# A change to a kernel

A Trainium2 kernel in raw Bass. Each change is traced through the code before it is run; then its result is given, and at the end why.

## The inputs

From the reference program:

~~~python
D_MODEL = 1024
BATCH = 1
SEQ = 256
DEPTH = 2
CTX_LEN = 256
GRID_W = 64
CONV_DIM = 512
CONV_K = 31
NA_HEADS = 8
HEAD_DIM = 64
NA_DIM = NA_HEADS * HEAD_DIM
NA_KH_MAX = 8
NA_KW = 16
ROPE_THETA = 10000.0
FFN_DIM = 2816
FFN_CONV_K = 3
N_BRANCH = 2
EPS = 1e-6
GLU_END = 2 * CONV_DIM
QKV_END = GLU_END + 3 * NA_DIM
IN_DIM = QKV_END + N_BRANCH * D_MODEL
N_MIXERS = 2
SB_HEADS = 16
SB_HEAD_DIM = D_MODEL // SB_HEADS
Q_BLOCK = 128
D_RNN = (D_MODEL * 5) // 4
LRU_BLOCKS = 10
LRU_BLOCK_W = D_RNN // LRU_BLOCKS
CONV_W = 4
LRU_C = 8.0
D_FF = ((8 * D_MODEL // 3 + 127) // 128) * 128
N_SUB = 3
MACARON_W = 0.5
N_SB_LAYERS = (DEPTH + 1) // 2
N_LRU_LAYERS = DEPTH // 2
_drawn_inputs = setup_inputs
def setup_inputs(seed=0):
    out = dict(first_inputs(seed))
    for name, value in second_inputs(seed + 1).items():
        if name != "x":
            out[name + "_2"] = value
    return out
def setup_inputs(seed=0):
    import zlib
    import numpy as np
    out = dict(_drawn_inputs(seed))
    spreads = {}
    factors = {'norm1_g': 8.0,
     'conv_dw_b': 6.096,
     'conv_ln_g': 8.0,
     'conv_ln_b': 8.0,
     'na_rpb': 8.0,
     'norm2_g': 5.443,
     'ffn_dw_b': 4.849,
     'lru_b_r_2': 7.524,
     'lru_b_i_2': 3.331,
     'final_norm_g_2': 2.803}
    for name, (base, spread) in spreads.items():
        noise = np.random.default_rng([zlib.crc32(name.encode()), seed]).standard_normal(out[name].shape)
        drawn = base * np.exp(spread * noise) if base else spread * noise
        out[name] = jnp.asarray(drawn.astype(out[name].dtype))
    for name, factor in factors.items():
        out[name] = (out[name] * factor).astype(out[name].dtype)
    return out
~~~

## The kernel

This version passes the check below. Parts that the changes do not touch are left out, as marked.

~~~python
from contextlib import ExitStack
from dataclasses import dataclass
import numpy as np
import concourse.bass as bass
from concourse import mybir
P = 128
D = 1024
T = 256
DC = D // P
GRID_W = 64
CONV_C, CONV_K = 4, 31
PAD = CONV_K // 2
UW = T + 2 * PAD + 2
HD = 64
NA_H, NA_C = 8, 4
SB_H = 16
FC = 22
FA = 12
RC = 10
LRU_SLAB = (3, 2)
LRU_PARTS = (range(0, 6), range(6, RC))
SLAB = 16 * P
CONV_SLAB = 10
CONV_AT = np.cumsum([0] + [CONV_SLAB] * 6 + [8] + [8, 3] * 4 + [8]).tolist() + [CONV_K * CONV_C]
ADDS = DC - 3
LN_AT = 6
HALF = SLAB // 2
EPS = 1e-6
N_MOD_A, N_MOD_B = 6 * D // 256, 9 * D // 256
N_MOD = 2 * N_MOD_A + 2 * N_MOD_B
N_FIRST = 8
N_DOUBLE = N_MOD_A + 9
SERIES = 10
# ... lines 34 to 38 left out
RADD = bass.bass_isa.ReduceOp.add
AXX = mybir.AxisListType.X
def param_columns():
    at, n = {}, 0
# ... lines 43 to 50 left out
        at[name] = (n, k)
        n += k
    return at, n
PCOL, NPARAM = param_columns()
TCOL = {"ident": (0, 128), "ones": (128, 128), "ntri": (256, 128), "nones": (384, 128), "cos": (512, 256),
# ... lines 56 to 75 left out
def build(nc, a):
# ... lines 77 to 81 left out
    def norm(x, kind, l, v, need, dest="h"):
# ... lines 83 to 102 left out
    def ffn_b(l, f, sub, mods=1):
# ... lines 104 to 136 left out
    of_kind, seen, before, n_h, n_bias, had_x = {}, {}, None, 0, 0, False
# ... lines 138 to 185 left out
    with ExitStack() as ctx:
        def sb(name, shape, dt=F32):
            return ctx.enter_context(nc.sbuf_tensor(name, shape, dt))
        def sem(name):
            return ctx.enter_context(nc.semaphore(name))
# ... lines 191 to 198 left out
        e_hi, e_lo = e_both[:, 0], e_both[:, 1]
        e_plain = nc.alloc_sbuf_tensor_at("e_plain", [P, 2, FC, T], F32, offset=e_at)
# ... lines 201 to 206 left out
        small = sb("small", [P, 8, RC])
        arena = sb("arena", [P, 11392])
        bias = sb("bias", [P, 2, 2, 256])
        idle = sb("idle", [P, T], F32R)
        masks = bias[:].rearrange("p a b c -> p (a b c)")[:, 0:NMASK]
        def view(at, *shape):
            n = int(np.prod(shape))
            v = arena[:, at:at + n]
# ... lines 215 to 219 left out
        dst = {"q": view(0, NA_C, T), "k": view(1024, NA_C, T), "kc": view(3072, NA_C, T),
               "v": view(2048, 2, 512), "vc": view(4096, 2, 512),
               "sbq": view(0, DC, T), "sbk": view(2048, DC, T), "sbv": view(4096, 2, D)}
        u_pad = view(5120, CONV_C, UW)
        cy = view(5120 + CONV_C * UW, CONV_C, T)
        free0 = 5120 + CONV_C * (UW + T)
        att_p = view(free0, 2, 2, 512)
        att_pt = view(free0 + 2048, 2, 4, T)
# ... lines 228 to 234 stand in the diff
        nrm = view(2048, 4, T)
        sb_z = view(6144, 2, 3, 384)
        l_gate, l_x, l_r = (view(RC * T * k, RC, T) for k in range(3))
        l_i, l_t = e_plain[:, 0, RC:2 * RC, :], e_plain[:, 1, RC:2 * RC, :]
        assert free0 + 4096 <= 11392 and 3 * RC * T <= 11392 and 6144 + 2304 <= 11392
        mod_first = [e_plain[:, e, DC * k:DC * (k + 1), :].rearrange("p a b -> p (a b)")
                     .rearrange("p (c k) -> p c k", c=2) for e in range(2) for k in range(2)] \
            + [view(9216, 2, D), modraw[:]]
        unused = res["x"][:, 0:4, :].rearrange("p a b -> p (a b)")
# ... lines 244 to 249 stand in the diff
        def pview(name, k):
            at, n = PCOL[name]
            return par[:, at:at + n].rearrange("p (c k) -> p c k", k=k)
        def table(name):
            at, n = TCOL[name]
            return tab[:, at:at + n]
        raw_in = [[sem(f"raw_in{p}{f}") for f in range(2)] for p in range(2)]
        hi_ready, lo_ready = sem("hi_ready"), sem("lo_ready")
        half_done = sem("half_done")
        setup_in = [sem(f"setup_in{k}") for k in range(4)]
        first_in = [sem(f"first_in{k}") for k in range(N_FIRST)]
        mod_in = [sem("mod_in0"), sem("mod_in1")]
        mod_done, mod_ctx_done = sem("mod_done"), sem("mod_ctx_done")
        vec_in = [sem(f"vec_in{k}") for k in range(3)]
        c_ready, masks_in, eps_set = sem("c_ready"), sem("masks_in"), sem("eps_set")
        dve_chain, act_chain = sem("dve_chain"), sem("act_chain")
        updated = sem("updated")
        sq_ready, sq_added, sum_ready, log_ready, std_ready = (
            sem(k) for k in ("sq_ready", "sq_added", "sum_ready", "log_ready", "std_ready"))
        norm_ready, hn_hi, hn_lo = sem("norm_ready"), sem("hn_hi"), sem("hn_lo")
        norm_out = sem("norm_out")
        glu_sig, glu_mul = sem("glu_sig"), sem("glu_mul")
        q_copied, r_copied, q_roped, v_copied = (sem(k) for k in ("q_copied", "r_copied", "q_roped", "v_copied"))
        conv_tap = sem("conv_tap")
        ln_sum, ln_centred, ln_sq, ln_var, ln_ms, ln_std = (sem(f"ln_{k}") for k in
# ... lines 275 to 281 stand in the diff
        up_lin, up_tap, up_silu, up_mul, up_hi, up_lo = (sem(f"up_{k}") for k in
                                                         ("lin", "tap", "silu", "mul", "hi", "lo"))
        upb_silu, upb_mul, upb_hi, upb_lo = (sem(f"upb_{k}") for k in ("silu", "mul", "hi", "lo"))
        st_z, st_ln, st_sp, st_r, st_v, st_w, st_o, st_hi, st_lo = (
            sem(f"st_{k}") for k in ("z", "ln", "sp", "r", "v", "w", "o", "hi", "lo"))
        lin_lin, lin_tap, lin_hi, lin_lo = (sem(f"lin_{k}") for k in ("lin", "tap", "hi", "lo"))
        lru_gates, lru_exp, lru_sq, lru_root, lru_y, lru_hi, lru_lo = (
            sem(f"lru_{k}") for k in ("gates", "exp", "sq", "root", "y", "hi", "lo"))
        stored, idle_set = sem("stored"), sem("idle_set")
        block = ctx.enter_context(nc.Block())
        def sweep(eng, s, body):
            n = s.bodies
# ... lines 294 to 301 left out
        def following(s, b, p, last):
            if p == 0:
                return s, b, 1
            if last:
                return (s.nxt, 0, 0) if s.nxt is not None else None
            return s, b + 1, 0
        def after_next(s, b, p, last):
            if last:
                return (s.nxt, 0, p) if s.nxt is not None else None
            return s, b + 1, p
        def prepare(split, s, b, p, last):
            split(following(s, b, p, last), 1)
            split(after_next(s, b, p, last), 0)
        def late(n):
            return after_next(n["before"], n["before"].bodies - 1, 1, True)
        def gate_chunks(b, p):
            at = sum(LRU_SLAB) * b + sum(LRU_SLAB[:p])
# ... lines 319 to 322 left out
        def wait_up(eng, s, value):
            if not isinstance(value, int) or value > 0:
                eng.wait_ge(s, value)
        @block.sync
        def _(sp):
# ... lines 328 to 350 left out
            for what, s in plan:
                if what == "norm" and s["kind"] == "fa":
                    sp.wait_ge(att_max, NA_H * n_attn)
# ... lines 354 to 383 left out
        def _(act):
            chain = [0]
            def link(ins):
                chain[0] += 1
                ins.then_inc(act_chain, 1)
                act.wait_ge(act_chain, chain[0])
            def split_hi(nx, f):
                if nx is None:
                    return
                s, b, p = nx
                g, w = s.g0 + 2 * b + p, s.width[p] // 2
                act.wait_ge(raw_in[p][f], 16 * (s.g0 // 2) + 16 + 16 * b)
                wait_up(act, half_done, 2 * g - 3 + f)
                nc.scalar.activation(w_hi[:, p, HALF * f:HALF * f + w], raw[:, p, HALF * f:HALF * f + w], ACT.Copy)\
                    .then_inc(hi_ready, 1)
# ... lines 399 to 404 left out
            nc.scalar.activation(small[:, 1, :], small[:, 0, :], ACT.Exp, scale=-1.0).then_inc(c_ready, 1)
            for g, f in ((0, 0), (0, 1), (1, 0)):
                split_hi((first, 0, g), f)
            def do_norm(n):
# ... lines 409 to 429 left out
                nc.scalar.activation(nrm[:, 1, :], nrm[:, 2, :], ACT.Exp, scale=-0.5).then_inc(std_ready, 1)
# ... lines 431 to 437 left out
            def do_glu(s):
                def body(b, is_first, last):
                    for p in range(2):
                        g, e = s.g0 + 2 * b + p, s.e0 + 2 * b + p
                        prepare(split_hi, s, b, p, last)
                        act.wait_ge(half_done, 2 * g + 2)
                        wait_up(act, glu_mul, e - 1)
                        nc.scalar.activation(scr[:, p, 0, :], pb[p][:, 1, 0:T], ACT.Sigmoid).then_inc(glu_sig, 1)
                sweep(act, s, body)
            def do_q(s):
                r = s.arg
                def body(b, is_first, last):
                    for p in range(2):
# ... lines 451 to 453 left out
                        act.wait_ge(half_done, 2 * g + 2)
# ... lines 455 to 457 left out
                        else:
                            o = dst[r["dst"]][:, j:j + 2, :]
                        nc.scalar.activation(o, pb[p][:, :, 0:T], ACT.Copy, scale=r["scale"])\
                            .then_inc(r_copied if r["rope"] else q_copied, 1)
                sweep(act, s, body)
            def do_v(s):
                def body(b, is_first, last):
                    for p in range(2):
                        g = s.g0 + 2 * b + p
                        j = 256 * (2 * b + p)
                        prepare(split_hi, s, b, p, last)
                        act.wait_ge(half_done, 2 * g + 2)
                        nc.scalar.activation(dst[s.arg["dst"]][:, :, j:j + 256], pb[p][:, :, 0:T], ACT.Copy)\
# ... lines 471 to 513 stand in the diff
                            act.wait_ge(ln_centred, 2 * i + k + 1)
                            nc.scalar.activation(ln_y[:, 2 * k:2 * k + 2, :], cy[:, 2 * k:2 * k + 2, :], ACT.Square)\
                                .then_inc(ln_sq, 1)
                    if h == LN_AT + 1:
                        act.wait_ge(ln_ms, i + 1)
                        link(nc.scalar.activation(ln_r[:, 2, :], ln_r[:, 0, :], ACT.Ln))
                        nc.scalar.activation(ln_r[:, 1, :], ln_r[:, 2, :], ACT.Exp, scale=-0.5).then_inc(ln_std, 1)
                for k in range(CONV_C):
                    act.wait_ge(ln_scaled, CONV_C * i + k + 1)
                    link(nc.scalar.activation(ln_y[:, k, :], cy[:, k, :], ACT.Silu, bias=pcol(f"ln_b{l}", k),
                                              scale=pcol(f"ln_g{l}", k)))
                    nc.scalar.activation(e_hi[:, k, :], ln_y[:, k, :], ACT.Copy).then_inc(ln_hi, 1)
                for f in range(4):
                    nc.scalar.activation(gates[:, :, 2 * f:2 * f + 2, :], gates[:, :, 2 * f:2 * f + 2, :],
                                         ACT.Sigmoid).then_inc(gm_sig, 1)
            def do_merge(s):
                def body(b, is_first, last):
                    for p in range(2):
                        prepare(split_hi, s, b, p, last)
                        for f in range(2):
                            k = 2 * (2 * b + p) + f
                            act.wait_ge(gm_sum, 2 * s.e0 + k + 1)
                            nc.scalar.activation(e_hi[:, 8 + k, :], scr2[:, 0, f, :], ACT.Copy).then_inc(gm_hi, 1)
# ... lines 537 to 558 left out
            def do_upa(s):
                l = s.arg["l"]
                taps, fb = pview(f"ffn_w{l}", 3), pview(f"ffn_b{l}", 1)
                def step(b, p, last, has_tail):
# ... lines 563 to 568 left out
                    act.wait_ge(half_done, 2 * g + 2)
                    wait_up(act, up_lo, e - 1)
                    nc.scalar.activation(scr[:, p, 0, :], pb[p][:, 0, 0:T], ACT.Identity,
                                         bias=fb[:, j, :], scale=taps[:, j, 1:2])
                    nc.scalar.activation(scr[:, p, 1, :], pb[p][:, 1, 0:T], ACT.Identity,
                                         bias=fb[:, FC + j, :], scale=taps[:, FC + j, 1:2]).then_inc(up_lin, 1)
                    if has_tail:
                        act.wait_ge(up_mul, e)
                        nc.scalar.activation(e_hi[:, j - 1, :], scr[:, 1 - p, 0, :], ACT.Copy).then_inc(up_hi, 1)
# ... lines 578 to 585 left out
                nc.scalar.activation(e_hi[:, FC - 1, :], scr[:, 1, 0, :], ACT.Copy).then_inc(up_hi, 1)
            def do_upb(s):
                def step(b, p, last, has_tail):
# ... lines 589 to 591 left out
                    if has_tail:
                        act.wait_ge(upb_mul, e)
                        nc.scalar.activation(e_hi[:, j - 1, :], scr[:, 1 - p, 1, :], ACT.Copy).then_inc(upb_hi, 1)
                    act.wait_ge(half_done, 2 * g + 2)
                    nc.scalar.activation(scr[:, p, 0, :], pb[p][:, 0, 0:T], ACT.Silu).then_inc(upb_silu, 1)
# ... lines 597 to 601 left out
                nc.scalar.activation(e_hi[:, FC - 1, :], scr[:, 1, 1, :], ACT.Copy).then_inc(upb_hi, 1)
            def do_stick(n):
                act.preload_act_table_set("natural_log_exp_and_others")
                for h in range(SB_H + 2):
                    if h < SB_H:
# ... lines 607 to 613 left out
                        nc.scalar.activation(w, w, ACT.Ln, bias=1.0).then_inc(st_ln, 1)
                    if 1 <= h <= SB_H:
                        k = h - 1
                        act.wait_ge(st_v, k + 1)
                        nc.scalar.activation(sb_z[:, k % 2, 2, :], sb_z[:, k % 2, 1, :], ACT.Exp).then_inc(st_w, 1)
                    if h >= 2:
# ... lines 620 to 622 left out
                        nc.scalar.activation(e_hi[r:r + HD, k // 2, :], ps_o[r:r + HD, k % 2, 0:T],
                                             ACT.Copy).then_inc(st_hi, 1)
            def do_lin(s):
                w = pview("lru_w", 4)
                def step(b, p, last, has_tail):
# ... lines 628 to 630 left out
                    act.wait_ge(half_done, 2 * g + 2)
                    nc.scalar.activation(l_gate[:, j, :], pb[p][:, 0, 0:T], ACT.Gelu_apprx_tanh)
                    nc.scalar.activation(l_x[:, j, :], pb[p][:, 1, 0:T], ACT.Identity,
                                         bias=pview("lru_b", 1)[:, j, :], scale=w[:, j, 3:4]).then_inc(lin_lin, 1)
# ... lines 635 to 686 left out
        def _(dve):
            chain = [0]
            def link(ins):
                chain[0] += 1
                ins.then_inc(dve_chain, 1)
                dve.wait_ge(dve_chain, chain[0])
            def split_lo(nx, f):
                if nx is None:
                    return
                s, b, p = nx
                g, w = s.g0 + 2 * b + p, s.width[p] // 2
                at = slice(HALF * f, HALF * f + w)
                dve.wait_ge(hi_ready, 2 * g + f + 1)
                nc.vector.tensor_tensor(w_lo[:, p, at], raw[:, p, HALF * f:HALF * f + w], w_hi[:, p, at].bitcast(F32),
                                        ALU.subtract).then_inc(lo_ready, 1)
# ... lines 702 to 711 left out
            def mods(s, b, p):
                if s is first and b == 0:
                    for m in range(2 + 3 * p, 5 + 3 * p):
                        columns(m, mod_first[m % 6], 0, 0, True)
                    if p == 1:
                        one_mod(s.m0, s.m0)
                    return
                if s.mods == 2:
                    one_mod(s.m0 + 2 * b + p, s.m0)
                if s.mods == 1:
                    one_mod(s.m0 + b, s.m0, (p,))
            def one_mod(m, m0, halves=(0, 1)):
                at = m if isinstance(m, int) else m0
# ... lines 725 to 754 left out
            nc.vector.memset(small[:, 0, :], EPS).then_inc(eps_set, 1)
# ... lines 756 to 779 left out
            def do_norm(n):
# ... lines 781 to 804 left out
                for k in range(DC):
                    dve.wait_ge(hn_hi, DC * n["ih"] + k + 1)
                    nc.vector.scalar_tensor_tensor(out=h_lo[:, k, :], in0=nsq[:, k, :], scalar=cols[:, 1, k:k + 1],
                                                   in1=h_hi[:, k, :].bitcast(F32), op0=ALU.add,
                                                   op1=ALU.subtract).then_inc(hn_lo, 1)
# ... lines 810 to 823 left out
            def conv_piece(l, k0, i):
                n0, n1 = CONV_AT[k0:k0 + 2]
                w = pview(f"conv_w{l}", CONV_K)
                base = conv_n * i
                if k0 == 0:
                    dve.wait_ge(glu_mul, 4 * (i + 1))
                for n in range(n0, n1):
                    t, j = n // CONV_C, n % CONV_C
                    o, u = cy[:, j, :], u_pad[:, j, t:t + T]
                    if t == 0:
                        ins = nc.vector.tensor_scalar(o, u, w[:, j, 0:1], pcol(f"conv_b{l}", j), ALU.mult, ALU.add)
                    else:
                        dve.wait_ge(conv_tap, base + n - CONV_C + 1)
                        ins = nc.vector.scalar_tensor_tensor(out=o, in0=u, scalar=w[:, j, t:t + 1], in1=o,
                                                             op0=ALU.mult, op1=ALU.add)
                    ins.then_inc(conv_tap, 1)
            conv_i = [0]
            def do_q(s):
                r = s.arg
                def body(b, is_first, last):
                    for p in range(2):
                        j = 2 * (2 * b + p)
                        prepare(split_lo, s, b, p, last)
                        if r["rope"]:
# ... lines 848 to 853 left out
                            nc.vector.tensor_tensor(o, o, q_sw, ALU.add).then_inc(q_roped, 1)
# ... lines 855 to 858 left out
            def do_v(s):
                def body(b, is_first, last):
                    for p in range(2):
                        prepare(split_lo, s, b, p, last)
                        if s.arg["conv"]:
                            conv_piece(s.arg["conv"][0], s.arg["conv"][1] + p, conv_i[0])
                        mods(s, b, p)
                sweep(dve, s, body)
                if s.arg["conv"]:
                    conv_i[0] += 1
            def do_gate(s):
                n_ = s.arg
                i, l, is_ctx = n_["i"], n_["l"], n_["ctx"]
                a0, keys, width = NA_H * i, 256 if is_ctx else 512, CONV_C * P
# ... lines 873 to 912 stand in the diff
                        link(nc.vector.tensor_scalar(ln_r[:, 4, :], ps_o[:, 0, T:2 * T], 1.0 / width, None, ALU.mult))
                        mean = ln_r[:, 4:5, :].broadcast_to([P, 2, T])
                        for k in range(2):
                            nc.vector.tensor_tensor(cy[:, 2 * k:2 * k + 2, :], cy[:, 2 * k:2 * k + 2, :], mean,
                                                    ALU.subtract).then_inc(ln_centred, 1)
                    if h == LN_AT + 1:
                        dve.wait_ge(ln_var, i + 1)
                        nc.vector.tensor_scalar(ln_r[:, 0, :], ps_o[:, 1, T:2 * T], 1.0 / width, EPS, ALU.mult, ALU.add)\
                            .then_inc(ln_ms, 1)
                    if h == LN_AT + 2:
                        dve.wait_ge(ln_std, i + 1)
                        dve.wait_ge(ln_centred, 2 * (i + 1))
                        newton_rsqrt(ln_r[:, 0, :], ln_r[:, 1, :], ln_r[:, 2, :], ln_r[:, 3, :])
# ... lines 926 to 933 stand in the diff
                        .then_inc(ln_lo, 1)
            def do_merge(s):
                def body(b, is_first, last):
                    for p in range(2):
                        j = 2 * b + p
                        g = s.g0 + j
                        prepare(split_lo, s, b, p, last)
                        for f in range(2):
                            k = 2 * j + f
                            dve.wait_ge(half_done, 2 * g + f + 1)
                            dve.wait_ge(gm_sig, s.e0 + j + 1)
                            wait_up(dve, gm_hi, 2 * s.e0 + k - 1)
                            nc.vector.tensor_tensor(scr[:, f, :, :], pb[p][:, f, :].rearrange("p (c t) -> p c t", c=2),
                                                    gates[:, :, k, :], ALU.mult).then_inc(gm_mul, 1)
# ... lines 948 to 950 left out
                        for f in range(2):
                            k = 2 * j + f
                            dve.wait_ge(gm_hi, 2 * s.e0 + k + 1)
                            nc.vector.tensor_tensor(e_lo[:, 8 + k, :], scr2[:, 0, f, :], e_hi[:, 8 + k, :].bitcast(F32),
                                                    ALU.subtract).then_inc(gm_lo, 1)
                        mods(s, b, p)
                sweep(dve, s, body)
            def gate_columns(r, x0):
                half = r.get("half")
# ... lines 960 to 963 left out
            def add_squares(s, k):
                dve.wait_ge(sq_ready, DC * s.norm_i + k + 1)
                wait_up(dve, sq_added, ADDS * s.fused_i + k - 1)
                nc.vector.tensor_tensor(nsq[:, 0, :], nsq[:, 0, :], nsq[:, k, :], ALU.add).then_inc(sq_added, 1)
            def do_out(s):
# ... lines 969 to 971 left out
                def body(b, is_first, last):
                    for p in range(2):
# ... lines 974 to 984 left out
                        dve.wait_ge(half_done, 2 * g + 2)
                        for q in range(2):
                            k = 2 * (2 * b + p) + q
                            nc.vector.scalar_tensor_tensor(out=x[:, k, :], in0=pb[p][:, q, 0:T],
                                                           scalar=cols[:, 2, k:k + 1], in1=x[:, k, :],
                                                           op0=ALU.mult, op1=ALU.add).then_inc(updated, 1)
                        mods(s, b, p)
                sweep(dve, s, body)
            def do_down(s):
# ... lines 994 to 997 left out
                gate = cols[:, 2, :].unsqueeze(2)
                def body(b, is_first, last):
                    for p in range(2):
# ... lines 1001 to 1007 left out
                        dve.wait_ge(half_done, 2 * (s.g0 + j) + 2)
# ... lines 1009 to 1099 left out
            def do_lin(s):
# ... lines 1101 to 1105 left out
                def step(b, p, last, has_tail):
# ... lines 1107 to 1109 left out
                    for k in range(1, 4):
                        if k > 1:
                            dve.wait_ge(lin_tap, 3 * j + k - 1)
                        nc.vector.scalar_tensor_tensor(out=l_x[:, j, k:T], in0=pb[p][:, 1, 0:T - k],
                                                       scalar=w[:, j, 3 - k:4 - k], in1=l_x[:, j, k:T],
                                                       op0=ALU.mult, op1=ALU.add).then_inc(lin_tap, 1)
# ... lines 1116 to 1124 left out
            def lru_square(j):
                dve.wait_ge(lru_exp, j + 1)
                link(nc.vector.tensor_tensor(l_x[:, j, :], l_r[:, j, :], l_r[:, j, :], ALU.mult))
                nc.vector.scalar_tensor_tensor(out=l_t[:, j, :], in0=l_x[:, j, :], scalar=1.0, in1=l_t[:, j, :],
                                               op0=ALU.add, op1=ALU.mult).then_inc(lru_sq, 1)
            def lru_scan(f):
                part = LRU_PARTS[f]
                at = slice(part.start, part.stop)
                dve.wait_ge(lru_root, f + 1)
                link(nc.vector.tensor_tensor(l_i[:, at, :], l_i[:, at, :], l_t[:, at, :], ALU.mult))
                for j in part:
                    ins = nc.vector.tensor_tensor_scan(l_x[:, j, :], l_r[:, j, :], l_i[:, j, :], 0.0,
# ... lines 1137 to 1175 left out
        def _(pe):
# ... lines 1177 to 1186 left out
            def freed(s, b, p):
                j = 2 * b + p
                return {"glu": lambda: (glu_mul, s.e0 + j + 1), "q": lambda: (q_copied, s.e0 + j + 1),
                        "qr": lambda: (r_copied, s.e0 + j + 1), "v": lambda: (v_copied, s.e0 + j + 1),
                        "gate": lambda: (gate_copied, s.e0 + j + 1), "merge": lambda: (gm_mul, 2 * (s.e0 + j + 1)),
                        "out": lambda: (updated, s.x0 + 2 * j + 2), "down": lambda: (updated, s.x0 + j + 1),
                        "upa": lambda: (up_tap, 4 * (s.e0 + j + 1)), "upb": lambda: (upb_mul, s.e0 + j + 1),
                        "lin": lambda: (lin_tap, 3 * (j + 1)), "lgate": lambda: (lru_gates, gate_chunks(b, p).stop)}[s.kind]()
            def chunks(s, b, p, f):
# ... lines 1196 to 1198 left out
                if s.kind == "out":
                    at = 8 if s.arg["kind"] == "a" else 0
                    return [(e_hi[:, at + k, :], e_lo[:, at + k, :]) for k in range(DC)]
                if s.kind == "down":
                    at, n = FA if part == 1 else 0, s.kc // 2
# ... lines 1204 to 1222 left out
            for what, s in plan:
                if what == "slabs":
                    gm_done[id(s)] = 2 * had.get("merge", 0)
                    up_done[id(s)] = had.get("upa" if isinstance(s.arg, dict) and s.arg.get("kind") == "a" else "upb",
                                             0) - FC
                    had[s.kind] = s.e0 + 2 * s.bodies
                    prior[id(s)] = before
                    before = s
            def free_banks(s, b, p, is_first):
                if not is_first:
# ... lines 1233 to 1239 stand in the diff
                if s.kind == "v":
                    for k in range(4 * f, 4 * f + 4):
                        for t in range(2):
                            x = [h[:, k, t * P:(t + 1) * P] for h in (h_hi, h_lo)]
                            w = [v[:, p, 256 * k:256 * (k + 1)] for v in (w_hi, w_lo)]
                            ins = mm3(pb[p][:, t, 0:256], x, w, k == 0, k == DC - 1)
                else:
                    xs = chunks(s, b, p, f)
                    n, one = len(xs), s.kind == "down"
                    for k, x in enumerate(xs):
                        if is_first and p == 0 and f == 0:
                            if s.kind == "merge" and k == 4:
                                pe.wait_ge(att_lo, NA_H * (s.e0 // 4 + 1))
                            if s.kind == "out" and s.arg["kind"] == "a":
                                pe.wait_ge(gm_lo, gm_done[id(s)] - DC + k + 1)
                        if s is after_lru and is_first and p == 0:
                            pe.wait_ge(lru_lo, n * f + k + 1)
                        c = HALF * f + P * k
                        if s.kind == "merge":
                            o, start, stop = pb[p][:, f, T * (k // 4):T * (k // 4 + 1)], k % 4 == 0, k % 4 == 3
# ... lines 1260 to 1266 stand in the diff
                        ins = mm3(o, (w_hi[:, p, c:c + P], w_lo[:, p, c:c + P]), x, start, stop)
                ins.then_inc(half_done, 1)
            def slab_after_norm(s):
                ih = s.after["ih"]
                pe.wait_ge(lo_ready, 2 * s.g0 + 2)
                for k in range(DC):
                    pe.wait_ge(hn_hi, DC * ih + k + 1)
                    for f in range(2):
                        c = HALF * f + P * k
                        nc.tensor.matmul(pb[0][:, f, 0:T], w_hi[:, 0, c:c + P], h_hi[:, k, :], start=k == 0, stop=False)
                        nc.tensor.matmul(pb[0][:, f, 0:T], w_lo[:, 0, c:c + P], h_hi[:, k, :], start=False, stop=False)
                for k in range(DC):
                    pe.wait_ge(hn_lo, DC * ih + k + 1)
                    for f in range(2):
                        c = HALF * f + P * k
                        ins = nc.tensor.matmul(pb[0][:, f, 0:T], w_hi[:, 0, c:c + P], h_lo[:, k, :], start=False,
                                               stop=k == DC - 1)
                        if k == DC - 1:
                            ins.then_inc(half_done, 1)
# ... lines 1286 to 1296 left out
            def do_norm(n):
                if n["fused"]:
# ... lines 1299 to 1301 left out
                    ins = sum_squares(n["i"], DC - 1, False, True)
                else:
                    for k in range(DC):
                        ins = sum_squares(n["i"], k, k == 0, k == DC - 1)
                ins.then_inc(sum_ready, 1)
                if n["dest"] != "y":
                    for k in range(IDLE_MM):
                        nc.tensor.matmul(ps_o[:, 1, 0:T], idle[:, 0:P], idle[:], start=True, stop=True)
            def do_gate(s):
                n_ = s.arg
                i, is_ctx, a0 = n_["i"], n_["ctx"], NA_H * n_["i"]
                nk = 2 if is_ctx else 4
                pe.wait_ge(q_copied, n_["had"]["q"])
                if not is_ctx:
# ... lines 1316 to 1343 stand in the diff
                        for k in range(CONV_C):
                            ins = nc.tensor.matmul(ps_o[:, 0, T:2 * T], ones, cy[:, k, :], start=k == 0,
                                                   stop=k == CONV_C - 1)
                        ins.then_inc(ln_sum, 1)
                    if h == LN_AT + 1:
                        for k in range(CONV_C):
                            pe.wait_ge(ln_sq, 2 * i + k // 2 + 1)
# ... lines 1351 to 1369 stand in the diff
                for h in range(SB_H + 2):
                    if h < SB_H:
                        wait_up(pe, st_sp, 3 * (h - 1))
                        c, r = h // 2, HD * (h % 2)
                        q, k_ = dst["sbq"][r:r + HD, c, :], dst["sbk"][r:r + HD, c, :]
                        nc.tensor.matmul(pb[0][:, h % 2, 0:256], k_[:, 0:P], q, start=True, stop=True)
                        nc.tensor.matmul(pb[0][:, h % 2, 256:384], k_[:, P:T], q[:, P:T], start=True, stop=True)\
                            .then_inc(st_z, 1)
                    if 1 <= h <= SB_H:
# ... lines 1379 to 1381 left out
                        w, o = sb_z[:, k % 2, 0, :], pb[1][:, k % 2, :]
                        nc.tensor.matmul(o[:, 256:384], table("ntri"), w[:, 256:384], start=True, stop=True)
                        nc.tensor.matmul(o[:, 0:128], table("ntri"), w[:, 0:128], start=True, stop=True)
# ... lines 1385 to 1423 left out
def _tables():
    t = np.zeros((P, NTAB), np.float32)
    def put(name, v):
        at, n = TCOL[name]
# ... lines 1428 to 1433 left out
    half = HD // 2
# ... lines 1435 to 1448 left out
    row, col = t // GRID_W, t % GRID_W
# ... lines 1450 to 1455 left out
def arrays_of(i):
    a = {"x": _fmajor(i["x"][0]), "ctx": _fmajor(i["ctx"][0])}
    par = np.zeros((P, NPARAM), np.float32)
    def put(name, v):
        at, n = PCOL[name]
        par[:, at:at + n] = v
    mod, bias = [], []
# ... lines 1463 to 1503 left out
    for p, at in enumerate((slice(0, LRU_SLAB[0]), slice(LRU_SLAB[0], None))):
# ... lines 1505 to 1527 left out
~~~

## The check

Each version is built for the chip and then run in the instruction-level simulator with its race detector on. The run must end, and the outputs must be finite and agree with the reference within bounds. A version can fail by a data race, a semaphore race, a deadlock, NaN or inf, wrong values, a read of memory that it has not written, or a refusal by the build. The simulator fills memory that was never written with NaN and refuses most reads of bytes that still belong to an earlier tile.

## Change 1, to the kernel above

~~~diff
--- before.py
+++ after.py
@@ -228,7 +228,6 @@
         gates = e_plain[:, :, 8:16, :]
         ln_y = e_plain[:, 0, 16:20, :]
         ln_r = e_plain[:, 1, 16:21, :]
-        diag = e_plain[:, 0, 20:22, :].rearrange("p a (t q) -> p a t q", t=2)
         scr = view(free0, 2, 2, T)
         scr2 = view(free0 + 1024, 2, 2, T)
         nsq = view(0, DC, T)
@@ -244,6 +243,7 @@
         pb = [ctx.enter_context(nc.psum_tensor(f"bank_pair{k}", [P, 2, 512], F32)) for k in range(2)]
         ps_t = ctx.enter_context(nc.psum_tensor("ps_t", [P, 2, 512], F32))
         ps_o = ctx.enter_context(nc.psum_tensor("ps_o", [P, 2, 512], F32))
+        ps_gate, ps_s = pb
         def pcol(name, k=0, n=1):
             at = PCOL[name][0] + k
             return par[:, at:at + n]
@@ -275,7 +275,7 @@
                                                             ("sum", "centred", "sq", "var", "ms", "std"))
         ln_scaled, ln_hi, ln_lo = sem("ln_scaled"), sem("ln_hi"), sem("ln_lo")
         bias_in = [sem("bias_in0"), sem("bias_in1")]
-        att_s, att_max, att_exp, att_diag = sem("att_s"), sem("att_max"), sem("att_exp"), sem("att_diag")
+        att_s, att_cc, att_max, att_exp, att_inv, att_norm = (sem(f"att_{k}") for k in ("s", "cc", "max", "exp", "inv", "norm"))
         att_t, att_tc, att_o, att_hi, att_lo = (sem(f"att_{k}") for k in ("t", "tc", "o", "hi", "lo"))
         gate_copied = sem("gate_copied")
         gm_sig, gm_mul, gm_sum, gm_hi, gm_lo = (sem(f"gm_{k}") for k in ("sig", "mul", "sum", "hi", "lo"))
@@ -471,43 +471,64 @@
                             .then_inc(v_copied, 1)
                 sweep(act, s, body)
             def load_bias(l, hd):
-                nc.scalar.dma_start(bias[:, hd % 2, :, :], a["rel_bias"][l, hd]).then_inc(bias_in[hd % 2], 16)
+                c, t = hd // 2, hd % 2
+                nc.scalar.dma_start(bias[:, t, :, :], a["rel_bias"][l, 2 * c:2 * c + 2, :, t, :]
+                                    .rearrange("h p k -> p h k")).then_inc(bias_in[t], 16)
             def do_gate(s):
                 n = s.arg
                 i, l, is_ctx = n["i"], n["l"], n["ctx"]
                 a0, keys = NA_H * i, 256 if is_ctx else 512
                 act.preload_act_table_set("natural_log_exp_and_others")
+                def gate_copy(j):
+                    act.wait_ge(half_done, 2 * (s.g0 + j) + 2)
+                    nc.scalar.activation(gates[:, :, j, :], ps_gate[:, j % 2, :].rearrange("p (c t) -> p c t", c=2),
+                                         ACT.Copy).then_inc(gate_copied, 1)
                 if not is_ctx:
                     wait_up(act, att_max, a0)
                     load_bias(l, 0)
                     load_bias(l, 1)
                 for h in range(NA_H + 2):
                     if h < NA_H:
+                        if not is_ctx:
+                            act.wait_ge(att_s, a0 + h + 1)
+                            wait_up(act, att_t, a0 + h - 1)
+                            nc.scalar.activation(att_p[:, h % 2, :, 256:512],
+                                                 ps_s[:, 1, :].rearrange("p (h k) -> p h k", h=2), ACT.Copy)\
+                                .then_inc(att_cc, 1)
+                    if 1 <= h <= NA_H:
+                        gate_copy(h - 1)
+                    if h < NA_H:
+                        at = (h // 2, h % 2, h // 2 == s.bodies - 1)
+                        split_hi(following(s, *at), 1)
                         act.wait_ge(att_max, a0 + h + 1)
                         if not is_ctx and h + 2 < NA_H:
                             load_bias(l, h + 2)
+                        if is_ctx:
+                            wait_up(act, att_t, a0 + h - 1)
                         for t in range(2):
-                            ins = nc.scalar.activation(att_p[:, h % 2, t, 0:keys], att_p[:, h % 2, t, 0:keys], ACT.Exp,
+                            scores = ps_s[:, t, 0:keys] if is_ctx else att_p[:, h % 2, t, :]
+                            ins = nc.scalar.activation(att_p[:, h % 2, t, 0:keys], scores, ACT.Exp,
                                                        bias=small[:, 4 + h % 2, t:t + 1],
                                                        accum_out=small[:, 6 + h % 2, t:t + 1])
                         ins.then_inc(att_exp, 1)
+                        split_hi(after_next(s, *at), 0)
+                        act.wait_ge(att_inv, a0 + h + 1)
+                        for t in range(2):
+                            ins = nc.scalar.activation(att_p[:, h % 2, t, 0:keys], att_p[:, h % 2, t, 0:keys], ACT.Copy,
+                                                       scale=small[:, 6 + h % 2, 2 + t:3 + t])
+                        ins.then_inc(att_norm, 1)
                     if 1 <= h <= NA_H:
-                        j, k = h - 1, h - 1
-                        prepare(split_hi, s, j // 2, j % 2, j // 2 == s.bodies - 1)
+                        k = h - 1
                         act.wait_ge(att_t, a0 + k + 1)
                         wait_up(act, att_o, a0 + k - 1)
                         nk = keys // P
                         nc.scalar.activation(
                             att_pt[:, k % 2, 0:nk, :].rearrange("p k (t q) -> p t k q", t=2),
                             ps_t[:, :, 0:keys].rearrange("p t (k q) -> p t k q", q=P), ACT.Copy).then_inc(att_tc, 1)
-                        act.wait_ge(half_done, 2 * (s.g0 + j) + 2)
-                        nc.scalar.activation(gates[:, :, j, :], pb[j % 2][:, 0, :].rearrange("p (c t) -> p c t", c=2),
-                                             ACT.Copy).then_inc(gate_copied, 1)
                     if h >= 2:
-                        k = h - 2
-                        r = HD * (k % 2)
-                        act.wait_ge(att_o, a0 + k + 1)
-                        nc.scalar.activation(e_hi[r:r + HD, CONV_C + k // 2, :], ps_o[r:r + HD, k % 2, 0:T],
+                        c, t = (h - 2) // 2, (h - 2) % 2
+                        act.wait_ge(att_o, a0 + h - 1)
+                        nc.scalar.activation(e_hi[:, CONV_C + c, P * t:P * (t + 1)], ps_o[:, t, 0:P],
                                              ACT.Copy).then_inc(att_hi, 1)
                     if h == LN_AT:
                         for k in range(2):
@@ -873,40 +894,35 @@
                 for h in range(NA_H + 2):
                     if h < NA_H:
                         dve.wait_ge(att_s, a0 + h + 1)
-                        wait_up(dve, att_t, a0 + h - 1)
-                        for t in range(2):
-                            if not is_ctx:
-                                if t == 0:
-                                    dve.wait_ge(bias_in[h % 2], 16 * (NA_H // 2 * n_["n_bias"] + h // 2 + 1))
-                                nc.vector.tensor_tensor(att_p[:, h % 2, t, 0:256], pb[t][:, 1, 0:256],
-                                                        bias[:, h % 2, t, :], ALU.add)
-                            ins = nc.vector.tensor_copy(att_p[:, h % 2, t, keys - 256:keys],
-                                                        pb[t][:, 1, keys - 256:keys])
-                        link(ins)
-                        link(nc.vector.tensor_reduce(small[:, 4 + h % 2, 2:4], att_p[:, h % 2, :, 0:keys], AXX, ALU.max))
+                        if is_ctx:
+                            scores = ps_s[:, :, 0:keys]
+                        else:
+                            wait_up(dve, att_t, a0 + h - 1)
+                            dve.wait_ge(bias_in[h % 2], 16 * (NA_H // 2 * n_["n_bias"] + h // 2 + 1))
+                            link(nc.vector.tensor_tensor(att_p[:, h % 2, :, 0:256],
+                                                         ps_s[:, 0, :].rearrange("p (h k) -> p h k", h=2),
+                                                         bias[:, h % 2, :, :], ALU.add))
+                            scores = att_p[:, h % 2, :, :]
+                            dve.wait_ge(att_cc, NA_H * n_["n_bias"] + h + 1)
+                        link(nc.vector.tensor_reduce(small[:, 4 + h % 2, 2:4], scores, AXX, ALU.max))
                         nc.vector.tensor_scalar(small[:, 4 + h % 2, 0:2], small[:, 4 + h % 2, 2:4], -1.0, None,
                                                 ALU.mult).then_inc(att_max, 1)
                     if h < LN_AT:
                         conv_piece(l, max(2 * h + 5, 6), i)
-                    if 1 <= h <= NA_H:
-                        j = h - 1
-                        prepare(split_lo, s, j // 2, j % 2, j // 2 == s.bodies - 1)
                     if h < NA_H:
+                        at = (h // 2, h % 2, h // 2 == s.bodies - 1)
+                        split_lo(following(s, *at), 1)
                         dve.wait_ge(att_exp, a0 + h + 1)
-                        link(nc.vector.reciprocal(small[:, 6 + h % 2, 2:4], small[:, 6 + h % 2, 0:2]))
-                        for t in range(2):
-                            ins = nc.vector.tensor_scalar(diag[:, h % 2, t, :], table("ident"),
-                                                          small[:, 6 + h % 2, 2 + t:3 + t], None, ALU.mult)
-                        ins.then_inc(att_diag, 1)
+                        nc.vector.reciprocal(small[:, 6 + h % 2, 2:4], small[:, 6 + h % 2, 0:2]).then_inc(att_inv, 1)
+                        split_lo(after_next(s, *at), 0)
                     if 1 <= h < LN_AT:
                         conv_piece(l, 2 * h + 6, i)
                     if h >= 2:
-                        k = h - 2
-                        r = HD * (k % 2)
-                        dve.wait_ge(att_hi, a0 + k + 1)
-                        nc.vector.tensor_tensor(e_lo[r:r + HD, CONV_C + k // 2, :], ps_o[r:r + HD, k % 2, 0:T],
-                                                e_hi[r:r + HD, CONV_C + k // 2, :].bitcast(F32), ALU.subtract)\
-                            .then_inc(att_lo, 1)
+                        c, t = (h - 2) // 2, (h - 2) % 2
+                        at = slice(P * t, P * (t + 1))
+                        dve.wait_ge(att_hi, a0 + h - 1)
+                        nc.vector.tensor_tensor(e_lo[:, CONV_C + c, at], ps_o[:, t, 0:P],
+                                                e_hi[:, CONV_C + c, at].bitcast(F32), ALU.subtract).then_inc(att_lo, 1)
                     if h == LN_AT:
                         dve.wait_ge(ln_sum, i + 1)
                         dve.wait_ge(conv_tap, conv_n * (i + 1))
@@ -926,8 +942,8 @@
                         for k in range(CONV_C):
                             nc.vector.tensor_tensor(cy[:, k, :], cy[:, k, :], ln_r[:, 3, :], ALU.mult)\
                                 .then_inc(ln_scaled, 1)
-                    if 1 <= h <= 2 * s.bodies:
-                        mods(s, (h - 1) // 2, (h - 1) % 2)
+                    if h < NA_H:
+                        mods(s, h // 2, h % 2)
                 for k in range(CONV_C):
                     dve.wait_ge(ln_hi, CONV_C * i + k + 1)
                     nc.vector.tensor_tensor(e_lo[:, k, :], ln_y[:, k, :], e_hi[:, k, :].bitcast(F32), ALU.subtract)\
@@ -1233,7 +1249,7 @@
                     pe.wait_ge(*freed(s, b - 1, p))
                 elif prior[id(s)] is not None:
                     q = prior[id(s)]
-                    pe.wait_ge(*freed(q, q.bodies - 1, p))
+                    pe.wait_ge(*freed(q, q.bodies - 1, 1 if q.kind == "gate" else p))
             def half(s, b, p, f, is_first):
                 g = s.g0 + 2 * b + p
                 pe.wait_ge(lo_ready, 2 * g + f + 1)
@@ -1260,7 +1276,7 @@
                         elif s.kind == "lgate":
                             o, start, stop = gate_sum(p, f, k), True, True
                         elif s.kind == "gate":
-                            o, start, stop = pb[p][:, 0, T * f:T * (f + 1)], k == 0, k == n - 1
+                            o, start, stop = ps_gate[:, p, T * f:T * (f + 1)], k == 0, k == n - 1
                         else:
                             o = pb[p][:, 0 if one else f, 0:T]
                             start, stop = k == 0 and not (one and f), k == n - 1 and not (one and not f)
@@ -1316,28 +1332,30 @@
                     pe.wait_ge(q_roped, n_["had"]["qr"])
                 pe.wait_ge(v_copied, n_["had"]["v"])
                 for h in range(NA_H + 2):
-                    j, k1, k2 = h - 1, h - 1, h - 2
-                    slab = 1 <= h <= NA_H
                     if h < NA_H:
-                        wait_up(pe, att_max, a0 + h)
-                        c, r = h // 2, HD * (h % 2)
-                        for t in range(2):
-                            q = dst["q"][r:r + HD, c, t * P:(t + 1) * P]
-                            keys = [dst["kc"]] if is_ctx else [dst["k"], dst["kc"]]
-                            for n_k, k_ in enumerate(keys):
-                                ins = nc.tensor.matmul(pb[t][:, 1, T * n_k:T * (n_k + 1)], q, k_[r:r + HD, c, :],
-                                                       start=True, stop=True)
+                        wait_up(pe, att_exp if is_ctx else att_max, a0 + h)
+                        c, t = h // 2, h % 2
+                        if is_ctx:
+                            parts = [(0, "kc", ps_s[:, 0, 0:T]), (1, "kc", ps_s[:, 1, 0:T])]
+                        else:
+                            parts = [(hd, name, ps_s[:, int(name == "kc"), T * hd:T * (hd + 1)])
+                                     for hd, name in ((0, "k"), (1, "kc"), (1, "k"), (0, "kc"))]
+                        for hd, name, o in parts:
+                            r = HD * hd
+                            ins = nc.tensor.matmul(o, dst["q"][r:r + HD, c, t * P:(t + 1) * P],
+                                                   dst[name][r:r + HD, c, :], start=True, stop=True)
                         ins.then_inc(att_s, 1)
-                    if slab:
-                        free_banks(s, j // 2, j % 2, j < 2)
-                        half(s, j // 2, j % 2, 0, j < 2)
-                        pe.wait_ge(att_diag, a0 + k1 + 1)
-                        wait_up(pe, att_tc, a0 + k1)
-                        for t in range(2):
+                        if h >= 2:
+                            free_banks(s, h // 2, h % 2, False)
+                        half(s, h // 2, h % 2, 0, h < 2)
+                    if 1 <= h <= NA_H:
+                        k = h - 1
+                        pe.wait_ge(att_norm, a0 + k + 1)
+                        wait_up(pe, att_tc, a0 + k)
+                        for hd in range(2):
                             for q in range(nk):
-                                ins = nc.tensor.matmul(ps_t[:, t, q * P:(q + 1) * P],
-                                                       att_p[:, k1 % 2, t, q * P:(q + 1) * P], diag[:, k1 % 2, t, :],
-                                                       start=True, stop=True)
+                                ins = nc.tensor.transpose(ps_t[:, hd, q * P:(q + 1) * P],
+                                                          att_p[:, k % 2, hd, q * P:(q + 1) * P], table("ident"))
                         ins.then_inc(att_t, 1)
                     if h == LN_AT:
                         pe.wait_ge(conv_tap, CONV_C * CONV_K * (i + 1))
@@ -1351,19 +1369,21 @@
                             ins = nc.tensor.matmul(ps_o[:, 1, T:2 * T], ones, ln_y[:, k, :], start=k == 0,
                                                    stop=k == CONV_C - 1)
                         ins.then_inc(ln_var, 1)
-                    if slab:
-                        half(s, j // 2, j % 2, 1, j < 2)
+                    if h < NA_H:
+                        half(s, h // 2, h % 2, 1, h < 2)
                     if h >= 2:
-                        c, r = k2 // 2, HD * (k2 % 2)
-                        pe.wait_ge(att_tc, a0 + k2 + 1)
-                        wait_up(pe, att_lo, a0 + k2 - 1)
+                        c, t = (h - 2) // 2, (h - 2) % 2
+                        pe.wait_ge(att_tc, a0 + h - 1)
+                        wait_up(pe, att_lo, a0 + h - 3)
                         for q in range(nk):
-                            v = (dst["vc"] if is_ctx else dst["v"])[:, q, HD * k2:HD * (k2 + 1)] if q < 2 else \
-                                dst["vc"][:, q - 2, HD * k2:HD * (k2 + 1)]
-                            ins = nc.tensor.matmul(ps_o[r:r + HD, k2 % 2, 0:T], v, att_pt[:, k2 % 2, q, :],
-                                                   start=q == 0, stop=q == nk - 1)
+                            for hd in range(2):
+                                at = slice(HD * (2 * c + hd), HD * (2 * c + hd + 1))
+                                v = dst["vc"][:, q, at] if is_ctx else \
+                                    (dst["v"][:, q, at] if q < 2 else dst["vc"][:, q - 2, at])
+                                ins = nc.tensor.matmul(ps_o[HD * hd:HD * (hd + 1), t, 0:P], v,
+                                                       att_pt[:, t, q, hd * P:(hd + 1) * P],
+                                                       start=q == 0, stop=q == nk - 1)
                         ins.then_inc(att_o, 1)
-                pe.wait_ge(att_max, a0 + NA_H)
             def do_stick(n):
                 pe.wait_ge(q_copied, n["had"]["q"])
                 pe.wait_ge(v_copied, n["had"]["v"])
~~~

### Trace

1. Hunks in order.
- `diag` goes; `ps_gate, ps_s = pb` aliases pb[0] and pb[1]. `att_diag` gives way to `att_cc`, `att_inv`, `att_norm`.
- ACT: `load_bias` loads two heads for query tile t. Added are `gate_copy`, a copy of `ps_s[:, 1, :]` into `att_p`, and a scaling pass. Exp reads `ps_s` for ctx, the split calls move, and the `e_hi` copy takes `ps_o[:, t, 0:P]`.
- DVE: bias add from `ps_s[:, 0, :]`, reduce after `att_cc`, reciprocal into `att_inv`; `split_lo` and `mods` move to step h.
- PE: `free_banks` for a prior gate; gate output in `ps_gate[:, p]`; four score matmuls; transposes; PV per head. The trailing `pe.wait_ge(att_max, a0 + NA_H)` goes, and `free_banks` runs only for h >= 2.

2. Shapes. Step h is now (c, t) = (h//2, h%2). `att_p[:, h%2, :, 256:512]` is [P,2,256], like the `ps_s[:, 1, :]` view. Both `att_pt` views are [P,2,nk,128] with the head as the size-2 axis, and PE reads `att_pt[:, t, q, hd*P:(hd+1)*P]`; k%2 equals t. PV gives [64,128] at partitions 0 or 64, and `e_hi[:, CONV_C + c, P*t:...]` covers all 8 (c,t). The fp32 transpose into fp32 PSUM is legal. The layout of `rel_bias` is left out; the old index `[l, hd]` into [P,2,256] fits head, partition, tile, key, as the new index uses it.

3. Score matmuls, not ctx. In issue order:
- (0,"k"): rows 0-63, bank A = `ps_s[:,0]`, columns 0:256.
- (1,"kc"): rows 64-127, bank B, columns 256:512.
- (1,"k"): rows 64-127, bank A, columns 256:512.
- (0,"kc"): rows 0-63, bank B, columns 0:256.

Each bank now takes writes from two row tiles, on all four quadrants, with no semaphore between. In the old code one head, so one row group, wrote a step's banks, and the next head waited on `att_max`. The Trainium skill, PSUM — Partial Sum Buffer, states that different row tiles may not reach one bank at once and that software must synchronise them. The Trainium skill, TensorE: Matmul & The Clock Gate, states that matmuls start and end in program order but that different row groups run concurrently. Does the interleave separate the writes? Matmul 3 shares rows with matmul 2, matmul 4 with matmul 1. Matmul 4 into bank B is held only by matmul 1's rows and start order, and no wait or increment stands between 1 and 3 or between 2 and 4. Two same-bank pairs have queue order only. For ctx each head has its own bank, so that case is clean.

4. Reuse of `ps_s` between steps. Not ctx: PE step h waits `att_max >= a0+h`. That increment follows the linked bias add (bank A) and `dve.wait_ge(att_cc, ...h+1)` (bank B copy done), so both readers are finished. DVE reads bank A and ACT bank B, which do not collide. Ctx: DVE's reduce precedes `att_max`, Exp follows it, PE waits `att_exp >= a0+h`. `att_cc` rises 8 times per non-ctx call, and `NA_H * n_bias + h + 1` matches the `bias_in` count of 4 loads per slot per call.

5. `att_p` slot h%2. ACT and DVE both wait `att_t >= a0+h-1`, the transposes of k = h-2. At h=5 that is a0+4, transposes of k=3, slot 1. Same-engine order: Exp, `att_exp`, reciprocal, `att_inv`, scale, `att_norm`, transposes, each edge by semaphore. The `att_exp` increment sits on the second Exp of a FIFO engine, as before.

6. `ps_gate`. Slab j writes bank j%2 of pb[0]. `gate_copy(j)` waits `half_done >= 2(g0+j)+2`; PE at h=2 waits `gate_copied >= e0+1`, copy 0, at h=7 copy 5. ACT reads bank (h-1)%2 while PE writes bank h%2. Consistent.

7. Dropped `free_banks` for h<2. Who frees pb[0] and pb[1] from the prior sweep? PE waits `q_copied`, `q_roped` (not ctx) and `v_copied` at the `had` totals before h=0. With `do_v` last, as `conv_i` advancing there suggests, `v_copied` covers both bank pairs. The plan is left out.

8. Dropped trailing `att_max` wait. Merge writes pb[1] after the gate sweep. PE at h=8 waits `att_norm >= a0+8`, which follows `att_inv`, `att_exp` and `att_max` of h=7, so all `ps_s` readers are done. For pb[0], `freed(q, 3, 1)` gives `gate_copied >= e0+8`, both banks read.

9. Deadlock, with g = g0+h. ACT step h: `gate_copy(h-1)` needs `half_done >= 2g`, PE's half(h-1,1), which needs `lo_ready >= 2g`, made at step h-2. `split_hi(following,1)` for slab g+1 waits `half_done >= 2g`, met. `split_hi(after_next,0)` for g+2 waits `2g+1`, half(h,0), issued right after the scores; at h>=2 it needs copy h-2, done at ACT step h-1. DVE `split_lo` for g+1 waits `hi_ready >= 2g+4`, which ACT makes before its `att_max` wait; `2g+5` comes before `att_inv` is awaited and after `att_exp`, and DVE's reciprocal comes first. PE step h transposes wait `att_norm` of h-1 and `att_tc` of h-2, both earlier on ACT. `att_hi` at h waits PV at PE step h, whose `att_tc >= a0+h-1` came from ACT step h-1. At h=6, ACT's `ln_centred` needs `ln_sum`, which PE issues after transposes k=5 and `conv_tap`; none needs ACT step 7. No cycle shows.

10. PV into `ps_o[:, t]`. Two groups are open in one bank, on quadrants 0-1 and 2-3. The zero region is per quadrant, so each `start` clears only its own bits; both use all 128 rows, so these are column tiles. `att_lo >= a0+h-3` frees bank t (k-2's readers). At h=6 the `ln_sum` group in bank 0 ends before PV k=4 starts, whose `start` clears bits, not data. DVE's mean read follows its `e_lo` after `att_hi`, the same bank parity as k%2 earlier, and PE next writes bank 0 at h=8 behind `att_lo >= a0+5`. That increment precedes the mean read; transposes at h=8 also wait `att_norm` of h=7, through DVE step 7, after the linked read. Ordered.

11. `ps_t` and `bias`. Transposes of k wait `att_tc >= a0+k`; `load_bias(h+2)` follows `att_max >= a0+h+1`, after the add that read the slot.

12. Weighing. Semaphore counts, values and deadlock close on printed lines. The open item is step 3: on every non-ctx step, matmuls from row tiles 0-63 and 64-127 write the same bank and quadrants with no semaphore. The interleave keeps adjacent matmuls on different banks, which may be enough if each pair finishes before the next begins, but no line enforces it. The forecast is a PSUM bank conflict reported as a data race at the first non-ctx gate step, with a pass as the close alternative.

Verdict before the run: it fails with a data race (chance of passing: 47 in 100).

### Result

The version failed with a data race.

~~~text
PsumBankConflict: PSUM bank conflict (core 0): PE WRITE(bank_pair1) and the earlier PE WRITE(bank_pair1) both use PSUM bank 2, partitions 0-31, and nothing orders them: the earlier instruction is PE instruction #3504 and engine PE is only synchronized with PE instructions through #3503. PSUM collision: two Tensor Engine matmuls from different row tiles (stationary operands at SBUF partitions 0 and 64, tiling mode 64x128) write the same PSUM bank quadrant (partitions 0-127 and 0-127) without ordering. The PE array runs different row tiles of one tiling mode concurrently; on trn2 this is NRT error 1004 (PSUM_COLLISION) at 4 or more fp32 columns per matmul and silently wrong sums at 1-2 columns.
Prior Instruction I-16477 :  PE Matmult wait:S[att_max]>=8 out=[dt.float32@bank_pair1_set:[[1024, 128], [1, 256]]] in=[dt.float32@arena_set+1024:[[11392, 64], [1, 256]], dt.float32@arena_set:[[11392, 64], [1, 128]]] start_tensor_calc=True stop_tensor_calc=True tile_size=(64, 128) tile_position=(0, 0) 
Current Instruction I-16479 :  PE Matmult out=[dt.float32@bank_pair1_set+256:[[1024, 128], [1, 256]]] in=[dt.float32@arena_set+730112:[[11392, 64], [1, 256]], dt.float32@arena_set+729088:[[11392, 64], [1, 128]]] start_tensor_calc=True stop_tensor_calc=True tile_size=(64, 128) tile_position=(64, 0) 
~~~

## Trying a fix

Step 3 found this. At `att_max` >= 8, PE #3504 is `(0,"k")` at tile_position (0, 0), and I-16479 is `(1,"k")` at (64, 0). Both write bank_pair1's first bank, reported as bank 2. The repair needs a completed PE wait before either bank changes row tile.

~~~diff
--- before.py
+++ after.py
@@ -278,4 +278,5 @@
         att_s, att_cc, att_max, att_exp, att_inv, att_norm = (sem(f"att_{k}") for k in ("s", "cc", "max", "exp", "inv", "norm"))
         att_t, att_tc, att_o, att_hi, att_lo = (sem(f"att_{k}") for k in ("t", "tc", "o", "hi", "lo"))
+        att_rows = sem("att_rows")
         gate_copied = sem("gate_copied")
         gm_sig, gm_mul, gm_sum, gm_hi, gm_lo = (sem(f"gm_{k}") for k in ("sig", "mul", "sum", "hi", "lo"))
@@ -1341,8 +1342,12 @@
                             parts = [(hd, name, ps_s[:, int(name == "kc"), T * hd:T * (hd + 1)])
                                      for hd, name in ((0, "k"), (1, "kc"), (1, "k"), (0, "kc"))]
-                        for hd, name, o in parts:
+                        for m, (hd, name, o) in enumerate(parts):
+                            if m == 2:
+                                pe.wait_ge(att_rows, NA_H * n_["n_bias"] + h + 1)
                             r = HD * hd
                             ins = nc.tensor.matmul(o, dst["q"][r:r + HD, c, t * P:(t + 1) * P],
                                                    dst[name][r:r + HD, c, :], start=True, stop=True)
+                            if m == 1 and not is_ctx:
+                                ins.then_inc(att_rows, 1)
                         ins.then_inc(att_s, 1)
                         if h >= 2:
~~~

The second matmul's increment follows completion of the first two, since matmuls complete in order. The wait therefore orders both same-bank pairs. The count rises 8 times per non-ctx call, matching `NA_H * n_["n_bias"] + h + 1`, and each later increment follows the earlier wait. The wait needs only earlier PE work, so it adds no cycle. One more semaphore and faults hidden behind the first conflict, such as the dropped `free_banks`, are the remaining risks. Chance of passing: 77 in 100.

The patched version passed the check.

The run confirms that one completion wait between the score pairs clears both same-bank pairs, and that the `att_rows` count and the dropped `free_banks` calls hold in the simulator; the patched version was not run on a chip. The patch cures the fault and keeps the four matmuls and their banks. It gives up any overlap of the second pair with the first. One bank per head would also mend it, but ScalarE and VectorE would then need ordering.

## Why change 1 failed

The rule that decides stands in the message and in the Trainium skill, PSUM — Partial Sum Buffer: different row tiles of one tiling mode run concurrently and may not write one bank quadrant without synchronisation by software. Before the change one head wrote in a step, and the next head waited on `att_max`. A chip could be harmed too: at 256 fp32 columns that page gives error 1004 where the writes overlap in time; whether these two would was not run on a chip.

The trace in hindsight. Step 3 decided it. Its second pair, matmuls 2 and 4 in the other bank, was not reported because the check stopped first; the wait in the patched version orders that pair as well.

The result settles the doubt in step 12 that alternating banks "may be enough": the checker does not accept it. Step 2 inferred the `rel_bias` layout and step 7 the sweep order, since the lines that give them are left out; the patch alters neither, and the patched version passes in the simulator.

To carry over. When matmuls whose operands start at different SBUF partitions (here 0 and 64, K=64) are regrouped over PSUM banks, list bank and quadrants for each row tile. Two row tiles of one tiling mode in one bank quadrant need a wait or an explicit drain between them, or separate banks or quadrants; alternating the issue order does not separate them.
